# A change to a kernel

A Trainium2 kernel in raw Bass. Each change is traced through the code before it is run; then its result is given, and at the end why.

## The inputs

From the reference program:

~~~python
D_MODEL = 1024
BATCH = 1
SEQ = 1024
DEPTH = 2
DEC_BATCH = 8
DEC_SEQ = 8
PAST_LEN = 2048
PAGE_SIZE = 128
N_EVEN = (DEPTH + 1) // 2
N_ODD = DEPTH // 2
HEAD_DIM = 64
NSA_HEADS = 8
NSA_KV_HEADS = 2
NSA_GROUP = NSA_HEADS // NSA_KV_HEADS
CMP_BLOCK = 64
SEL_BLOCK = CMP_BLOCK
CMP_HIDDEN = 64
SEL_TOPK = 16
NSA_WINDOW = 512
SEL_FORCE = 1.0e4
SSM_HEADS = 8
SSM_HEAD_DIM = 64
SSM_D_INNER = SSM_HEADS * SSM_HEAD_DIM
SSM_GROUPS = 2
SSM_STATE = 128
SSM_CONV = 4
SSM_CHUNK = 128
SSM_CONV_DIM = SSM_D_INNER + 2 * SSM_GROUPS * SSM_STATE
SWA_HEADS = 16
SWA_KV_HEADS = 2
SWA_GROUP = SWA_HEADS // SWA_KV_HEADS
SWA_WINDOW = 128
FFN_HIDDEN = -(-8 * D_MODEL // (3 * 256)) * 256
Q_BLK = 128
RMS_EPS = 1e-6
NSA_WIDTH = NSA_HEADS * HEAD_DIM
NSA_KV_WIDTH = 2 * NSA_KV_HEADS * HEAD_DIM
EVEN_SPLITS = (NSA_WIDTH, NSA_KV_WIDTH, NSA_KV_WIDTH, NSA_KV_WIDTH, 3 * NSA_HEADS, SSM_D_INNER, SSM_CONV_DIM, SSM_HEADS)
EVEN_PROJ = sum(EVEN_SPLITS)
F32 = jnp.float32
~~~

The reference program's inputs, by name, type and shape:

~~~text
x_prompt: float32 [1, 1024, 1024]
x_sample: float32 [8, 8, 1024]
cache_nsa_cmp_kv: float32 [1, 160, 128, 2, 2, 64]
cache_nsa_slc_kv: float32 [1, 160, 128, 2, 2, 64]
state_nsa_win_kv: float32 [1, 8, 512, 2, 2, 64]
state_ssm: float32 [1, 8, 8, 64, 128]
state_ssm_conv: float32 [1, 8, 3, 1024]
state_swa_kv: float32 [1, 8, 128, 2, 2, 64]
page_table: int32 [8, 16]
norm_mix: float32 [2, 1024]
norm_ffn: float32 [2, 1024]
norm_final: float32 [1024]
w_in_even: float32 [1, 1024, 2848]
w_out_even: float32 [1, 1024, 1024]
cmp_pe_k: float32 [1, 64, 64]
cmp_w1_k: float32 [1, 64, 64, 64]
cmp_w2_k: float32 [1, 64, 64]
cmp_pe_v: float32 [1, 64, 64]
cmp_w1_v: float32 [1, 64, 64, 64]
cmp_w2_v: float32 [1, 64, 64]
ssm_conv_w: float32 [1, 4, 1024]
ssm_conv_b: float32 [1, 1024]
ssm_dt_bias: float32 [1, 8]
ssm_a_log: float32 [1, 8]
ssm_d: float32 [1, 8]
ssm_norm: float32 [1, 512]
w_in_odd: float32 [1, 1024, 1280]
w_out_odd: float32 [1, 1024, 1024]
swa_sinks: float32 [1, 16]
w_gate_up: float32 [2, 1024, 5632]
w_down: float32 [2, 2816, 1024]
~~~

## The kernel

This version passes the check below. Parts that the changes do not touch are left out, as marked.

~~~python
from contextlib import ExitStack
import numpy as np
import concourse.bass as bass
from concourse import mybir
F32 = mybir.dt.float32
F32R = mybir.dt.float32r
I32 = mybir.dt.int32
ALU = mybir.AluOpType
ACT = mybir.ActivationFunctionType
AX_X = mybir.AxisListType.X
P = 128
HALF = 64
D_MODEL = 1024
KC = D_MODEL // P
SEQ = 1024
NB = 8
DL = 8
TS = NB * DL
T = SEQ + TS
PT = SEQ // P
NT = PT + 1
PAST = 2048
PAGE = 128
NPAGE = PAST // PAGE
ALLPAGES = NB * NPAGE
HD = 64
G = 2
R0 = 4
R1 = 8
BLK = 64
NCB = PAST // BLK
PCB = SEQ // BLK
TOPK = 16
WIN0 = 512
WIN1 = 128
SH = 8
# ... lines 37 to 49 left out
SLOTS = 3
KVW = 3 * 256
KVG = KVW + 24
COL_KV = 512
COL_Z = COL_KV + KVG
COL_X = COL_Z + SX
COL_DT = COL_X + 1024
XPAD = CONV - 1
# ... lines 58 to 64 stand in the diff
def slopes(n):
    return 2.0 ** (-8.0 * np.arange(1, n + 1) / n)
def constants():
    f = np.float32
    c = {}
    p = np.arange(P)
# ... lines 71 to 75 left out
    dw = dist[:, SEQ - WIN0 - P:]
    c["bias_win"] = np.stack([np.where((dw >= 0) & (dw <= WIN0), -s0[g * R0] * dw, NEG) for g in range(G)], 1)
# ... lines 78 to 80 left out
    tc = np.arange(PT)[None, :, None] * P + p[:, None, None] - ((np.arange(PCB) + 1) * BLK - 1)[None, None]
# ... lines 82 to 85 left out
    b2, g, r, t = p // 64, p // 32 % 2, p // 8 % 4, p % 8
    sl = s0[g * R0 + r]
    c["dec_off"] = sl[:, None] * np.arange(BLK)[None]
    c["dec_blk"] = -sl[:, None] * (PAST + t[:, None] - BLK * np.arange(NCB)[None])
    dw = WIN0 + t[:, None] - np.arange(WIN0)[None]
    c["dec_win"] = np.where(dw <= WIN0, -sl[:, None] * dw, NEG)
    c["dec_cmp"] = -sl[:, None] * (PAST + t[:, None] - ((np.arange(NCB) + 1) * BLK - 1)[None])
    j = np.arange(TS)
    bp = np.arange(NB // 2)
    own = (j // DL)[None, None] == (2 * bp[None, :, None] + b2[:, None, None])
    dn = t[:, None, None] - (j % DL)[None, None]
    c["dec_new"] = np.where(own & (dn >= 0), -sl[:, None, None] * dn, NEG)
    q = 64 * b2 + 32 * g + t
    c["over_heads"] = (q[:, None] == q[None, :]) * 1.0
    c["earlier"] = np.broadcast_to(np.arange(NCB)[None, :] < np.arange(NCB)[:, None], (P, NCB, NCB)) * 1.0
    c["tok_rows"] = ((j[:, None, None]) == (DL * (2 * bp[None, :, None] + b2[None, None]) + t[None, None])) * 1.0
# ... lines 102 to 104 left out
    dw = WIN1 + t[:, None] - np.arange(WIN1)[None]
    c["swa_buf"] = np.where(dw <= WIN1, -sl1[:, None] * dw, NEG)
# ... lines 107 to 120 left out
INPUTS = ["x_prompt", "x_sample", "cache_nsa_cmp_kv", "cache_nsa_slc_kv", "state_nsa_win_kv", "state_ssm",
# ... lines 122 to 135 left out
        self.engine, self.sem, self.n = engine, sem, 0
# ... lines 137 to 140 left out
def build(nc, d, const):
    ctx = ExitStack()
    with ctx:
# ... lines 144 to 146 left out
        def sem(name):
            if name not in sems:
                sems[name] = ctx.enter_context(nc.semaphore(name))
            return sems[name]
        x0, h0, kv0, q0, z0, b0, w0 = 0, 8704, 17408, 24536, 28888, 33240, 42160
# ... lines 152 to 165 left out
        def at(start, *shape, parts=P):
            size = int(np.prod(shape))
            v = arena[0:parts, start:start + size]
            if len(shape) == 2:
                v = v.rearrange("p (a b) -> p a b", a=shape[0])
            if len(shape) == 3:
                v = v.rearrange("p (a b c) -> p a b c", a=shape[0], b=shape[1])
            if len(shape) == 4:
                v = v.rearrange("p (a b c e) -> p a b c e", a=shape[0], b=shape[1], c=shape[2])
            return v
# ... lines 176 to 197 left out
        peb = sb("peb", [P, 2])
# ... lines 199 to 206 left out
        table = sb("table", [1, ALLPAGES], I32)
        dtok = sb("dtok", [P, NT, 16])
        small = sb("small", [P, 64])
        ps = ctx.enter_context(nc.psum_tensor("ps", [P, 8, 512], F32))
        stage_end = sem("stage_end")
        w_split = sem("w_split")
        w_ready = [sem(f"w_ready{s}") for s in range(SLOTS)]
# ... lines 214 to 222 left out
        cmp_pages = d["cache_nsa_cmp_kv"][0].rearrange("n p a g e -> n p (a g e)")
        slc_pages = d["cache_nsa_slc_kv"][0].rearrange("n p a g e -> n p (a g e)")
# ... lines 225 to 243 left out
        PROJ0 = len(panels)
        def out_panel0(m):
            src = d["w_out_even"][0]
# ... lines 247 to 252 left out
        def out_panel1(m):
            src = d["w_out_odd"][0]
# ... lines 255 to 280 left out
        total = [0] * SLOTS
        for n, p in enumerate(panels):
            total[n % SLOTS] += 16 * len(p(wp[0]))
            w_count.append(total[n % SLOTS])
        class Engine:
            def __init__(self, e, ns, chain):
                self.e, self.ns, self.stage, self.panel, self.seen = e, ns, 0, 0, [0, 0]
                self.chain = Chain(e, sem(f"chain_{chain}"))
                self.count = {}
            def end_stage(self, name):
                assert STAGES[self.stage] == name, name
                self.stage += 1
                self.ns.drain().then_inc(stage_end, 1)
                self.e.wait_ge(stage_end, 4 * self.stage)
# ... lines 295 to 298 left out
            def next_panel(self):
                n = self.panel
                self.panel += 1
                self.e.wait_ge(w_ready[n % SLOTS], w_count[n])
                return wp[n % SLOTS]
            def free_panel(self, semaphore, value):
                panel_done.append((semaphore, value))
# ... lines 306 to 311 left out
            def unit_wait(self, s):
                self.seen[s] += 1
                self.e.wait_ge(unit_ready[s], self.seen[s])
        def f32(x):
            return x.bitcast(F32)
# ... lines 317 to 335 stand in the diff
        m_seg = at(b0, SH, P)
        m_eac = at(b0 + 1024, SH, P)
        m_cb = at(b0 + 2048, G, P)
        m_xdt = at(b0 + 2304, SH, HD)
        m_xw = at(b0 + 2816, SH, HD)
# ... lines 341 to 344 left out
        m_bd = [at(b0 + g * 1024, NB, SN, parts=TS) for g in range(G)]
        conv_pack = cst[:, 264:264 + XC * 27].rearrange("p (c k) -> p c k", c=XC)
        free_b = b0 + R0 * T
        loads = {
            "setup_in": [(ident[:], const["ident"]),
                         (rows84[0:16], d["norm_mix"].rearrange("l (c p) -> (l c) p", p=P)),
                         (rows84[16:32], d["norm_ffn"].rearrange("l (c p) -> (l c) p", p=P)),
                         (rows84[32:40], d["norm_final"].rearrange("(c p) -> c p", p=P)),
                         (rows84[40:44], d["ssm_norm"][0].rearrange("(c p) -> c p", p=P)),
                         (rows84[44:76], d["ssm_conv_w"][0].rearrange("k (c p) -> (k c) p", p=P)),
                         (rows84[76:84], d["ssm_conv_b"][0].rearrange("(c p) -> c p", p=P)),
# ... lines 356 to 360 left out
            "table_in": [(table[:], d["page_table"].rearrange("b n -> (b n)").rearrange("(a n) -> a n", a=1))],
        }
        block = ctx.enter_context(nc.Block())
        def load(e, name, after=None):
            if after:
                e.wait_ge(stage_end, END[after])
            for dst, src in loads[name]:
                e.dma_start(dst, src).then_inc(sem(name), 16)
        def loaded(e, name):
            e.wait_ge(sem(name), 16 * len(loads[name]))
        def setup_pe(pe, E):
            loaded(pe, "setup_in")
            pe.wait_ge(sem("ones_set"), 1)
            nc.tensor.transpose(ps[:, 0, 0:84], rows84, ident[0:84, 0:84])
# ... lines 375 to 377 left out
            nc.tensor.matmul(ps[:, 1, 0:1], sinkx, ones[0:1, 0:1], start=True, stop=True)\
                .then_inc(sem("setup_mm"), 1)
        def setup_dve(dve, E):
            nc.vector.memset(ones[:], 1.0).then_inc(sem("ones_set"), 1)
            nc.vector.memset(eps_c[:], EPS)
            loaded(dve, "setup_in")
            nc.vector.tensor_copy(sinkx.rearrange("p (h t) -> p h t", t=DL),
# ... lines 385 to 388 left out
            for h2 in range(2):
                half = slice(h2 * HD, (h2 + 1) * HD)
                nc.vector.tensor_copy(d_col[half, :], ps[half, 0, 144 + h2:152:2])
            nc.vector.tensor_copy(sink_col[:], ps[:, 1, 0:1])
        def setup_act(act, E):
# ... lines 394 to 437 stand in the diff
                        half = slice(b * HD, (b + 1) * HD)
                        rhs = hid[half, kv].rearrange("p (n g) -> p n g", g=G)[:, :, g]
                        mm = nc.tensor.matmul(ps[g * HD:(g + 1) * HD, 4 + 2 * kv + b, 0:ALLPAGES], w2[half, kv], rhs,
                                              start=True, stop=True)
            mm.then_inc(sem("blocks_mm"), 1)
            pe.wait_ge(sem("blocks_out"), 1)
            for b in range(NB):
                mm = nc.tensor.transpose(ps[0:NCB, b // 4, (b % 4) * P:(b % 4 + 1) * P], vcT[:, b * NCB:(b + 1) * NCB],
# ... lines 446 to 459 stand in the diff
                nc.vector.tensor_copy(kcT[:].rearrange("p (n b) -> p n b", b=2)[:, :, b], ps[:, 4 + b, 0:ALLPAGES])
                mm = nc.vector.tensor_copy(vcT.rearrange("p (n b) -> p n b", b=2)[:, :, b], ps[:, 6 + b, 0:ALLPAGES])
            mm.then_inc(sem("blocks_out"), 1)
            dve.wait_ge(sem("blocks_mm"), 2)
            for h in range(2):
                nc.vector.tensor_copy(vc[:, 4 * h:4 * h + 4, :], ps[0:NCB, h].rearrange("p (b c) -> p b c", b=4))
        def tile_n(i):
            return P if i < PT else TS
        def load_sp(sp):
            sp.wait_ge(stage_end, END["cache"])
            for i in range(NT):
                if i >= 2:
                    sp.wait_ge(sem("x_used"), i - 1)
                src = d["x_prompt"][0, i * P:(i + 1) * P] if i < PT else d["x_sample"].rearrange("b t n -> (b t) n")
                sp.dma_start(xin[i % 2][0:tile_n(i)], src).then_inc(sem(f"x_in{i % 2}"), 16)
# ... lines 475 to 492 left out
        def load_act(act, E):
            for i in range(NT):
                n = tile_n(i)
                act.wait_ge(sem("x_used"), i + 1)
                nc.scalar.copy(xT[:, 4:8, i * P:i * P + n],
# ... lines 498 to 500 left out
        def norm_pe(pe, E, N):
            for c in range(0, N["n"], 2):
                pe.wait_ge(sem("norm_pair"), E.after("norm_pair") + 1)
                for s, (a, b) in enumerate(SPLIT):
# ... lines 505 to 508 left out
        def norm_act(act, E, N):
            for c in range(N["n"]):
                nc.scalar.activation(N["sq"](c), N["src"](c), ACT.Square).then_inc(sem("norm_sq"), 1)
            act.wait_ge(sem("norm_mm"), E.after("norm_mm") + 1)
            for s, (a, b) in enumerate(SPLIT):
                i = nc.scalar.activation(rs_flat[:, a:b], ps[:, s, 0:b - a], ACT.Ln, scale=1.0 / N["width"], bias=eps_c[:])
            E.chain(i)
            nc.scalar.activation(rs_flat, rs_flat, ACT.Exp, scale=-0.5).then_inc(sem("norm_rstd"), 1)
            if N["split"]:
                for c in range(N["n"]):
                    act.wait_ge(sem("norm_raw"), E.after("norm_raw") + 1)
                    nc.scalar.copy(h_hi[c][:], h_raw[:, c]).then_inc(sem("norm_hi"), 1)
# ... lines 521 to 584 left out
        def proj0_out(E, which, scaled, copy):
            for u, (kind, c) in enumerate(EVEN):
# ... lines 587 to 589 left out
                E.unit_wait(which)
                for j, (a, b) in enumerate(SPLIT):
                    src = ps[0:SH if kind == "dt" else P, 3 * which + j, 0:b - a]
# ... lines 593 to 604 left out
                i.then_inc(unit_free[which], 1)
# ... lines 606 to 670 left out
        def store(e, dst, src):
            stores[0] += 1
            e.dma_start(dst, src).then_inc(stored, 16)
# ... lines 674 to 697 left out
        def conv_act(act, E):
            act.wait_ge(sem("conv_stored"), 32)
            for c in range(XC):
                for out, taps in conv_taps(c):
                    i = nc.scalar.activation(out, taps[0], ACT.Identity, scale=cols[:, CONV_W + c:CONV_W + c + 1],
                                             bias=cols[:, CONV_B + c:CONV_B + c + 1])
# ... lines 704 to 864 left out
        def ssm_act(act, E):
# ... lines 866 to 879 left out
            for b in range(NB):
# ... lines 881 to 883 left out
                nc.scalar.copy(s0t, ps[:, 5 + 2 * (b % 2)]).then_inc(sem("s0t_ready"), 1)
# ... lines 885 to 904 left out
        def cmp_sp(sp):
            load(sp, "cmp_bias_in", "ssm")
            sp.wait_ge(sem("w1c_zero"), 1)
            for kv, w in enumerate(("cmp_w1_k", "cmp_w1_v")):
                if kv:
                    sp.wait_ge(sem("w1c_used"), 1)
                for b in range(2):
                    sp.dma_start(w1c[b * BLK:(b + 1) * BLK, :, b * HD:(b + 1) * HD], d[w][0]).then_inc(sem("w1c_in"), 16)
        def cmp_pool(pool, E):
            nc.gpsimd.memset(w1c, 0.0).then_inc(sem("w1c_zero"), 1)
        def cmp_pe(pe, E):
            for kv in range(2):
                pe.wait_ge(sem("w1c_in"), 32 * (kv + 1))
# ... lines 918 to 924 left out
            for kv in range(2):
                for b in range(2):
                    for g in range(G):
                        half = slice(b * HD, (b + 1) * HD)
# ... lines 929 to 933 left out
            for i in range(PT):
                for r in range(R0):
                    for g in range(G):
                        o = (i * R0 + r) * PCB
                        half = slice(g * HD, (g + 1) * HD)
                        mm = nc.tensor.matmul(ps[:, 4 + g, o:o + PCB], qT[half, r, toks(i)], kcp[half],
# ... lines 940 to 945 left out
        def cmp_act(act, E):
            for kv in range(2):
                act.wait_ge(sem("w1c_used"), kv + 1)
                nc.scalar.activation(hid_p[:, kv], ps[:, kv, 0:PT * G], ACT.Gelu_apprx_tanh, bias=peb[:, kv:kv + 1])\
# ... lines 950 to 952 left out
        def cmp_dve(dve, E):
            v, ch = nc.vector, E.chain
# ... lines 955 to 960 left out
            loaded(dve, "cmp_bias_in")
# ... lines 962 to 982 left out
            for k in range(2):
                v.tensor_copy(pcT[:, 4 * k:4 * k + 4], ps[:, 6 + k].rearrange("p (i t) -> p i t", i=4))
        kS, kW = at(h0, 1, T)[:, 0], at(h0 + T, 1, T)[:, 0]
        bias_s = at(h0 + 2 * T, G, SEQ)
        bias_w = at(h0 + 2 * T + 2048, G, WIN0 + P)
# ... lines 988 to 994 stand in the diff
        def key_tiles(u):
            _, i, _, br = UNITS[u]
            n = i + 1 if br == 0 else min(i + 1, WIN0 // P + 1)
            return i + 1 - n, n
        groups, first_group = [], []
# ... lines 1000 to 1004 left out
        def attn_pe(pe, E):
            for k, (dst0, col) in enumerate(((0, 256), (3, 512))):
# ... lines 1007 to 1014 left out
            for step in range(n_units + 5):
                if step < n_units:
# ... lines 1017 to 1021 left out
                    half = slice(g * HD, (g + 1) * HD)
                    keys = (kS, kW)[br]
                    for a in range(0, n * P, 512):
                        b = min(a + 512, n * P)
                        mm = nc.tensor.matmul(ps[:, 2 * (u % 2) + a // 512, 0:b - a], qT[half, r, toks(i)],
                                              keys[half, j0 * P + a:j0 * P + b], start=True, stop=True)
# ... lines 1028 to 1061 left out
        def copy_groups(e, copy, u, which):
            for k in range(first_group[u], first_group[u + 1]):
                _, j, n = groups[k]
                if k % 2 == which:
# ... lines 1066 to 1068 left out
                    copy(pt2[u % 2][:, j:j + n], ps[:, 4 + k % 2, 0:n * P].rearrange("p (j t) -> p j t", j=n))\
                        .then_inc(sem(f"at_copied{which}"), 1)
        def attn_dve(dve, E):
# ... lines 1072 to 1076 left out
            def finish(ri):
# ... lines 1078 to 1084 left out
                o, bank = ob[ri % 2], ps[:, 6 + ri % 2]
# ... lines 1086 to 1088 left out
                for br in range(2):
                    for g in range(G):
                        k = g * 2 + br
                        ins = v.scalar_tensor_tensor(out=o[:, g], in0=bank[:, k * HD:(k + 1) * HD],
# ... lines 1093 to 1097 left out
            for step in range(n_units + 5):
                if step < n_units:
# ... lines 1100 to 1105 left out
                    bias = (bias_s, bias_w)[br]
# ... lines 1107 to 1111 left out
                    v.tensor_tensor_reduce(sp3[u % 3][:, 0:n],
                                           ps[:, 2 * (u % 2):2 * (u % 2) + 2].rearrange("p b c -> p (b c)")[:, 0:n],
                                           bias[:, g, bias.shape[2] - n:], -1.0, -NEG, ALU.add, ALU.min,
# ... lines 1115 to 1119 left out
            v.tensor_copy(knew[:, 0], kS[:, SEQ:])
            ch(v.tensor_copy(knew[:, 1], kW[:, SEQ:]))
            ch(v.memset(qbd[:], 0.0))
            for g in range(G):
                half = slice(g * HD, (g + 1) * HD)
                v.tensor_copy(qbd[half, :, g * 32:(g + 1) * 32].rearrange("p b (r t) -> p b r t", r=R0),
                              qT[half, :, SEQ:].rearrange("p r (b t) -> p b r t", b=NB))
        def attn_act(act, E):
            act.wait_ge(sem("kt_tr"), 2)
            nc.scalar.copy(kW, ps[:, 3:6].rearrange("p b c -> p (b c)")[:, 0:T]).then_inc(sem("kt_w"), 1)
            n_units = len(UNITS)
            def out(ri):
                r, i = UNITS[4 * ri][:2]
                act.wait_ge(sem("at_ot"), ri + 1)
                nc.scalar.copy(oN[:, r, toks(i)], ps[:, 6 + ri % 2, 384:512]).then_inc(sem("at_oT"), 1)
            for step in range(n_units + 5):
                if step < n_units:
# ... lines 1137 to 1141 left out
                        act.wait_ge(sem("at_o"), u // 4 - 1)
                    nc.scalar.activation(sp3[u % 3][:, 0:n], sp3[u % 3][:, 0:n], ACT.Exp, scale=-1.0,
                                         bias=negm[:, u % 4:u % 4 + 1], accum_out=den8[:, s:s + 1])\
                        .then_inc(sem("at_exp"), 1)
                if 2 <= step < n_units + 2:
                    copy_groups(act, nc.scalar.copy, step - 2, 1)
# ... lines 1148 to 1167 stand in the diff
                           (pick, const["gate_pick"]), (dec_win, const["dec_win"]),
                           (earlier, const["earlier"].rearrange("p a b -> p (a b)"))]
        NEW_S = kvt[0:TS, PT, 256:512]
        NEW_W = kvt[0:TS, PT, 512:768]
        dgroups = []
        for bp in range(NB // 2):
            for b in (2 * bp, 2 * bp + 1):
                dgroups += [("k", bp, b, j) for j in range(4)] + [("kw", bp, b, 0)]
# ... lines 1176 to 1192 stand in the diff
                part = slice(b % 2 * HD, (b % 2 + 1) * HD)
                nc.tensor.matmul(ps[part, 0, b // 2 * NCB:(b // 2 + 1) * NCB], qbd[:, b], kcT[:, b * NCB:(b + 1) * NCB],
                                 start=True, stop=True)
            for bp in range(NB // 2):
                mm = nc.tensor.matmul(ps[:, 1, bp * 24:(bp + 1) * 24], tok_rows[:, bp], gates[0:TS, PT],
                                      start=True, stop=True)
            mm.then_inc(sem("dt_c"), 1)
            pe.wait_ge(sem("dt_pc"), 1)
            nc.tensor.matmul(ps[:, 2, 0:P], over, pc.rearrange("p b n -> p (b n)"), start=True, stop=True)\
# ... lines 1202 to 1204 left out
                if k >= 2:
                    pe.wait_ge(sem(f"dt_cp{k % 2}"), k // 2)
                return ps[:, 6 + k % 2]
            def copied(k):
                for j in (k - 1, k):
                    pe.wait_ge(sem(f"dt_cp{j % 2}"), j // 2 + 1)
# ... lines 1211 to 1222 stand in the diff
                    if b2 == 0:
                        pe.wait_ge(sem("dt_sel"), 1)
                        if bp:
                            pe.wait_ge(sem("dt_out"), bp)
                    part = slice(b2 * HD, (b2 + 1) * HD)
# ... lines 1228 to 1231 left out
                    nc.tensor.matmul(ps[part, 5, 0:TS], qbd[:, b], knew[:, 0], start=True, stop=True)
                    nc.tensor.matmul(ps[part, 5, TS:2 * TS], qbd[:, b], knew[:, 1], start=True, stop=True)\
                        .then_inc(sem("dt_qk"), 1)
                pe.wait_ge(sem("dt_p"), bp + 1)
                for j in range(6):
                    bank = group(k)
                    k += 1
                    if j < 5:
                        for i in range(4):
                            src = ds[:, 8 * j + 2 * i:8 * j + 2 * i + 2].rearrange("p a b -> p (a b)") if j < 4 \
                                else dw[:, i * P:(i + 1) * P]
                            mm = nc.tensor.transpose(bank[:, i * P:(i + 1) * P], src, ident[:])
                    else:
                        nc.tensor.transpose(bank[0:TS, 0:P], ds[:, NCB], ident[:])
                        nc.tensor.transpose(bank[0:TS, P:2 * P], dw[:, WIN0:], ident[:])
                        mm = nc.tensor.transpose(bank[0:NCB, 2 * P:3 * P], pc[:, bp], ident[:])
                    mm.then_inc(sem("dt_tr"), 1)
                copied(k - 1)
                for b2 in range(2):
                    b = 2 * bp + b2
                    c = slice(b2 * HD, (b2 + 1) * HD)
# ... lines 1253 to 1259 stand in the diff
                    mm = nc.tensor.matmul(out, NEW_W[:, P:], ptx[:, 1, c], start=False, stop=True)
                mm.then_inc(sem("dt_pv"), 1)
        def dec_copies(e, copy, which, kinds, bp, b=None):
            for k, (kind, gp, gb, j) in enumerate(dgroups):
                if k % 2 != which or kind not in kinds or gp != bp or (b is not None and gb != b):
# ... lines 1265 to 1268 left out
                if kind[0] == "p" and bp:
                    e.wait_ge(sem("dt_pv"), bp)
                bank = ps[:, 6 + k % 2]
                b4 = bank.rearrange("p (a b) -> p a b", a=4)
                if kind == "k":
                    i = copy(kts[:, 4 * j:4 * j + 4], b4)
                elif kind == "kw":
                    i = copy(ktw, b4)
                elif kind == "p":
                    i = copy(pts[:, 4 * j:4 * j + 4], b4)
                elif kind == "pw":
                    i = copy(ptw, b4)
                else:
                    copy(ptx[:, 0:2], b4[0:TS, 0:2])
                    i = copy(ptx[0:NCB, 2], bank[0:NCB, 2 * P:3 * P])
                i.then_inc(sem(f"dt_cp{which}"), 1)
        def dec_act(act, E):
            act.wait_ge(sem("dt_cs"), 1)
            nc.scalar.activation(pc, pc, ACT.Exp).then_inc(sem("dt_ce"), 1)
            for bp in range(NB // 2):
                dec_copies(act, nc.scalar.copy, 1, ("k", "kw"), bp)
                act.wait_ge(sem("dt_ms"), bp + 1)
                nc.scalar.activation(ds, ds, ACT.Exp, scale=-1.0, bias=small[:, 0:1], accum_out=small[:, 2:3])
                act.wait_ge(sem("dt_mw"), bp + 1)
                nc.scalar.activation(dw, dw, ACT.Exp, bias=small[:, 1:2], accum_out=small[:, 3:4])\
                    .then_inc(sem("dt_e"), 1)
                dec_copies(act, nc.scalar.copy, 1, ("p", "pw", "px"), bp)
        def dec_dve(dve, E):
            v, ch = nc.vector, E.chain
            loaded(dve, "dec_in")
# ... lines 1299 to 1303 left out
            ch(v.tensor_reduce(grow, gp.rearrange("p b (h k) -> p b k h", k=3), AX_X, ALU.add))
            ch(v.tensor_tensor(pc, ps[:, 0, 0:P].rearrange("p (b n) -> p b n", b=4),
                               dec_cmp.unsqueeze(1).to_broadcast([P, 4, NCB]), ALU.add))
            ch(v.tensor_reduce(m4, pc, AX_X, ALU.max))
            v.tensor_tensor(pc, pc, m4.unsqueeze(2).to_broadcast([P, 4, NCB]), ALU.subtract).then_inc(sem("dt_cs"), 1)
            dve.wait_ge(sem("dt_ce"), 1)
            ch(v.tensor_reduce(d4, pc, AX_X, ALU.add))
            ch(v.reciprocal(d4, d4))
            v.tensor_tensor(pc, pc, d4.unsqueeze(2).to_broadcast([P, 4, NCB]), ALU.mult).then_inc(sem("dt_pc"), 1)
            dve.wait_ge(sem("dt_c"), 2)
            ch(v.tensor_copy(imp, ps[:, 2, 0:P].rearrange("p (b n) -> p b n", b=4)))
            for bp in range(NB // 2):
                other = imp[:, bp].unsqueeze(1).to_broadcast([P, NCB, NCB])
# ... lines 1317 to 1329 left out
            for bp in range(NB // 2):
# ... lines 1331 to 1345 left out
                v.tensor_scalar(dw, dw, small[:, 5:6], None, ALU.mult).then_inc(sem("dt_p"), 1)
                dec_copies(dve, v.tensor_copy, 0, ("p", "pw", "px"), bp)
                dve.wait_ge(sem("dt_pv"), bp + 1)
                for b2 in range(2):
                    for g in range(G):
                        half = slice(g * HD, (g + 1) * HD)
# ... lines 1352 to 1372 left out
        def split_unit(pe, E, s, chunks, w_of, rhs_of, first_of_stage=False):
# ... lines 1374 to 1388 left out
        def pool_split(pool, E, count):
            for _ in range(count):
# ... lines 1391 to 1393 left out
                nc.gpsimd.tensor_tensor(w_lo[n % SLOTS][:], w, f32(w_hi[n % SLOTS][:]), ALU.subtract).then_inc(w_split, 1)
# ... lines 1395 to 1416 left out
        def ffn_act(act, E):
            for f, e in FGROUPS:
                for k in range(f, e):
# ... lines 1420 to 1425 left out
                    nc.scalar.copy(a_hi[k - f][:], a_raw[:, k - f]).then_inc(sem("hidden_hi"), 1)
# ... lines 1427 to 1450 left out
        def proj1_out(E, ns, which, scaled, copy):
            token_major_out(E, ns, copy, which, [256], kvt1)
            for r in range(R1):
# ... lines 1454 to 1456 left out
                E.unit_wait(which)
                for j, (a, b) in enumerate(SPLIT):
                    i = scaled(qT1[:, r, a:b], ps[:, 3 * which + j, 0:b - a], HD ** -0.5)
                i.then_inc(unit_free[which], 1)
# ... lines 1461 to 1469 left out
        def swa_pe(pe, E):
# ... lines 1471 to 1476 left out
            for step in range(n_units + 4):
                if step < n_units:
# ... lines 1479 to 1481 left out
                    for k in range(4):
                        i, g = 2 * i2 + k // 2, k % 2
                        half = slice(g * HD, (g + 1) * HD)
# ... lines 1485 to 1526 left out
        def swa_copy(e, copy, u, ii):
# ... lines 1528 to 1530 left out
            src = ps[:, 4 + ii].rearrange("p (k t) -> p k t", k=4)
            dst = pt1[u % 2][:, 4 * ii:4 * ii + 4]
            if U1[u][1] == 0 and ii == 0:
                src, dst = src[:, 1::2], dst[:, 1::2]
            copy(dst, src).then_inc(sem(f"sw_copied{ii}"), 1)
        def swa_dve(dve, E):
# ... lines 1537 to 1541 left out
            for step in range(n_units + 3):
                if step < n_units:
# ... lines 1544 to 1549 left out
                    bias = bias1[:, 2 * r:2 * r + 2]
# ... lines 1551 to 1583 left out
        def swa_act(act, E):
            n_units = len(U1)
            for step in range(n_units + 4):
                if step < n_units:
# ... lines 1588 to 1593 left out
                    for k in range(4):
                        i = nc.scalar.activation(s1[u % 2][:, k], s1[u % 2][:, k], ACT.Exp,
                                                 bias=neg1[u % 2][:, k:k + 1], accum_out=dn[:, k:k + 1])
# ... lines 1597 to 1643 left out
        def swa_dec_dve(dve, E):
            v, ch = nc.vector, E.chain
            ch(v.memset(qbd1, 0.0))
            for g in range(G):
                half = slice(g * HD, (g + 1) * HD)
# ... lines 1649 to 1677 left out
            for k in range(2):
                for g in range(G):
                    half = slice(g * HD, (g + 1) * HD)
                    src = ps[half, 2 + k].rearrange("p (b g r t) -> p b g r t", b=4, g=G, r=R1)[:, :, g]
# ... lines 1682 to 1700 left out
        def store_copy(e, copy, which):
            for i in range(NT):
# ... lines 1703 to 1706 left out
                copy(yo[i % 2][0:n, which * 512:(which + 1) * 512], ps[0:n, 2 * (i % 2) + which])\
                    .then_inc(sem(f"y_half{which}"), 1)
# ... lines 1709 to 1722 left out
        def norm(n, src, dst, g0, width, sq=None, split=False):
# ... lines 1724 to 1763 left out
        def _(dve):
            E = Engine(dve, nc.vector, "dve")
            body = {"setup": setup_dve, "cache": cache_dve, "load": load_dve, "proj0": proj0_dve, "prep": prep_dve,
                    "conv": conv_dve, "ssm": ssm_dve, "cmp": cmp_dve, "attn": attn_dve, "dec": dec_dve,
# ... lines 1768 to 1779 left out
        def _(pool):
            E = Engine(pool, nc.gpsimd, "pool")
            body = {"cache": cache_pool, "prep": prep_pool, "ssm": ssm_pool, "cmp": cmp_pool, "swa": swa_pool}
            for name in STAGES:
                if name in ("ffn0", "ffn1"):
                    E.panel = len(panels) - N_FFN if name == "ffn1" else PROJ0 + 4
                    pool_split(pool, E, SLOTS)
                    norm_pool(pool, E, NORMS[name])
                    pool_split(pool, E, N_FFN - SLOTS)
# ... lines 1789 to 1795 left out
        def _(sp):
            sent = [0]
            def weights(upto):
                while sent[0] < upto:
                    n = sent[0]
                    if n >= SLOTS:
                        sp.wait_ge(*panel_done[n - SLOTS])
                    for dst, src in panels[n](wp[n % SLOTS]):
                        sp.dma_start(dst, src).then_inc(w_ready[n % SLOTS], 16)
                    sent[0] += 1
            load(sp, "setup_in")
            load(sp, "table_in")
            loaded(sp, "table_in")
            cache_sp(sp)
            weights(SLOTS)
# ... lines 1811 to 1822 stand in the diff
            weights(n + 5 + SLOTS)
            load(sp, "dec1_in", "proj1")
            load(sp, "new1_in", "swa")
            weights(len(panels))
            store_sp(sp)
# ... lines 1828 to 1849 left out
~~~

## The check

Each version is built for the chip and then run in the instruction-level simulator with its race detector on. The run must end, and the outputs must be finite and agree with the reference within bounds. A version can fail by a data race, a semaphore race, a deadlock, NaN or inf, wrong values, a read of memory that it has not written, or a refusal by the build. The simulator fills memory that was never written with NaN and refuses most reads of bytes that still belong to an earlier tile.

## Change 1, to the kernel above

~~~diff
--- before.py
+++ after.py
@@ -58,7 +58,7 @@
 XS0 = XPAD + SEQ
 XW = XS0 + NB * (XPAD + DL)
 ARENA = 48304
-PG = 32
+LD = 8
 STAGES = ["setup", "cache", "load", "proj0", "prep", "conv", "ssm", "cmp", "attn", "dec", "out0", "ffn0",
           "proj1", "swa", "swa_dec", "out1", "ffn1", "store"]
 END = {name: 4 * (n + 1) for n, name in enumerate(STAGES)}
@@ -317,19 +317,20 @@
         def gain(kind, l=0):
             return {"mix": KC * l, "ffn": 2 * KC + KC * l, "final": 4 * KC, "ssm": 5 * KC}[kind]
         CONV_W, CONV_B = 44, 76
-        PGC = PG + 1
-        xg = [at(h0 + s * PGC * 256, PGC, 256) for s in range(2)]
-        w1b = [at(h0 + 2 * PGC * 256 + s * BLK * P, BLK, P) for s in range(2)]
-        hid = at(x0, 2, NPAGE * NB * G)
-        vcT = at(x0 + 512, 1, NB * NCB)[:, 0]
+        CP = ALLPAGES + 1
+        EH = BLK // 2
+        xg = at(0, CP, 256)
+        w1b = [at(CP * 256 + s * EH * P, EH, P) for s in range(2)]
+        hid = at(CP * 256 + 2 * EH * P, 2, ALLPAGES * G)
+        vcT = at(CP * 256 + 2 * EH * P + 2 * ALLPAGES * G, 1, NB * NCB)[:, 0]
         xin = [at(kv0 + s * D_MODEL, D_MODEL, 1)[:, :, 0] for s in range(2)]
         dtraw = rstd[0:SH].rearrange("p a b -> p (a b)")[:, 0:T]
         acum = dtraw
         hv = [at(h0 + i * T, 1, T, parts=SH)[:, 0] for i in range(6)]
         conv_in = at(h0 + 6 * T, 1, 1024, parts=NB * XPAD)[:, 0]
         conv_out = at(h0 + 7 * T, 1, 1024, parts=(NB + 1) * XPAD)[:, 0]
-        rows84 = at(x0, 1, P, parts=84)[:, 0]
-        sinkx = at(x0 + P, 1, P, parts=1)[:, 0]
+        rows84 = at(w0, 1, P, parts=84)[:, 0]
+        sinkx = at(w0 + P, 1, P, parts=1)[:, 0]
         cst = sqr[:].rearrange("p a b -> p (a b)")
         causal, causal8 = cst[:, 0:128], cst[0:TS, 128:192]
         own_seq, last_tok = cst[0:TS, 192:200], cst[0:TS, 200:264]
@@ -394,44 +395,43 @@
             loaded(act, "setup_in")
             E.chain(nc.scalar.activation(head_c[:, 2:3], head_c[:, 1:2], ACT.Exp))
             nc.scalar.mul(head_c[:, 2:3], head_c[:, 2:3], -1.0)
-        NG = ALLPAGES // PG
-        NCOL = PGC * G
+        def page_loads(e, pool_view, slot, first, semaphore):
+            pages = [e.value_load(table[0:1, first + i:first + i + 1], min_val=0, max_val=159) for i in range(LD)]
+            for i, page in enumerate(pages):
+                e.dma_start(slot(i), pool_view[bass.ds(page, 1)].rearrange("a p n -> p (a n)")).then_inc(semaphore, 16)
+        def cache_pages(e, which):
+            for first in range(which * LD, ALLPAGES, 2 * LD):
+                page_loads(e, cmp_pages, lambda i: xg[:, first + i], first, sem(f"pages_in{which}"))
         def cache_sp(sp):
-            for kv, (w, pe_) in enumerate((("cmp_w1_k", "cmp_pe_k"), ("cmp_w1_v", "cmp_pe_v"))):
+            sp.wait_ge(sem("w1_zero"), 2)
+            for kv, pe_ in enumerate(("cmp_pe_k", "cmp_pe_v")):
                 for b in range(2):
-                    half = slice(b * BLK, (b + 1) * BLK)
-                    sp.wait_ge(sem("w1_zero"), 2)
-                    sp.dma_start(w1b[kv][half, :, b * HD:(b + 1) * HD], d[w][0]).then_inc(sem("w1_in"), 16)
-                    for s in range(2):
-                        for g in range(G):
-                            c = kv * P + g * HD
-                            sp.dma_start(xg[s][half, PG, c:c + HD], d[pe_][0]).then_inc(sem("pe_in"), 16)
-            for n in range(NG):
-                if n >= 2:
-                    sp.wait_ge(sem("hid_mm"), 2 * (n - 1))
-                for j in range(0, PG, 8):
-                    pages = [sp.value_load(table[0:1, n * PG + j + i:n * PG + j + i + 1], min_val=0, max_val=159)
-                             for i in range(8)]
-                    for i, page in enumerate(pages):
-                        sp.dma_start(xg[n % 2][:, j + i, :], cmp_pages[bass.ds(page, 1)].rearrange("a p n -> p (a n)"))\
-                            .then_inc(sem(f"pages_in{n % 2}"), 16)
+                    for g in range(G):
+                        sp.dma_start(xg[b * BLK:(b + 1) * BLK, ALLPAGES, kv * P + g * HD:kv * P + (g + 1) * HD], d[pe_][0])\
+                            .then_inc(sem("pe_in"), 16)
+            cache_pages(sp, 0)
+            for q in range(4):
+                if q >= 2:
+                    sp.wait_ge(sem("w1_used"), q - 1)
+                w = d[("cmp_w1_k", "cmp_w1_v")[q // 2]][0][:, (q % 2) * EH:(q % 2 + 1) * EH]
+                for b in range(2):
+                    sp.dma_start(w1b[q % 2][b * BLK:(b + 1) * BLK, :, b * HD:(b + 1) * HD], w)\
+                        .then_inc(sem(f"w1_in{q % 2}"), 16)
         def cache_pool(pool, E):
-            for kv in range(2):
-                nc.gpsimd.memset(w1b[kv][:], 0.0).then_inc(sem("w1_zero"), 1)
+            for w in w1b:
+                nc.gpsimd.memset(w, 0.0).then_inc(sem("w1_zero"), 1)
         def cache_pe(pe, E):
-            pe.wait_ge(sem("w1_in"), 64)
-            pe.wait_ge(sem("pe_in"), 16 * 16)
-            for n in range(NG):
-                pe.wait_ge(sem(f"pages_in{n % 2}"), 16 * PG * (n // 2 + 1))
-                if n >= 2:
-                    pe.wait_ge(sem("hid_out"), 2 * (n - 1))
-                for kv in range(2):
-                    for e in range(HD):
-                        mm = nc.tensor.matmul(ps[:, 2 * (n % 2) + kv, 0:NCOL], w1b[kv][:, e, :],
-                                              xg[n % 2][:, :, kv * P + e:(kv + 1) * P:HD],
-                                              start=e == 0, stop=e == HD - 1)
-                    mm.then_inc(sem("hid_mm"), 1)
-            pe.wait_ge(sem("hid_out"), 2 * NG)
+            pe.wait_ge(sem("pe_in"), 16 * 8)
+            for which in range(2):
+                pe.wait_ge(sem(f"pages_in{which}"), 16 * ALLPAGES // 2)
+            for q in range(4):
+                pe.wait_ge(sem(f"w1_in{q % 2}"), 32 * (q // 2 + 1))
+                for e in range(EH):
+                    c = q // 2 * P + q % 2 * EH + e
+                    mm = nc.tensor.matmul(ps[:, q // 2, 0:CP * G], w1b[q % 2][:, e, :], xg[:, :, c:c // P * P + P:HD],
+                                          start=q % 2 == 0 and e == 0, stop=q % 2 == 1 and e == EH - 1)
+                mm.then_inc(sem("w1_used"), 1)
+            pe.wait_ge(sem("hid_out"), 2)
             for kv in range(2):
                 for b in range(2):
                     for g in range(G):
@@ -446,14 +446,13 @@
                                          ident[:])
             mm.then_inc(sem("blocks_mm"), 1)
         def cache_act(act, E):
-            for n in range(NG):
-                for kv in range(2):
-                    bank = ps[:, 2 * (n % 2) + kv]
-                    act.wait_ge(sem("hid_mm"), 2 * n + kv + 1)
-                    if n == 0:
-                        E.chain(nc.scalar.copy(peb[:, kv:kv + 1], bank[:, PG * G:PG * G + 1]))
-                    nc.scalar.activation(hid[:, kv, n * PG * G:(n + 1) * PG * G], bank[:, 0:PG * G],
-                                         ACT.Gelu_apprx_tanh, bias=peb[:, kv:kv + 1]).then_inc(sem("hid_out"), 1)
+            loaded(act, "table_in")
+            cache_pages(act, 1)
+            for kv in range(2):
+                act.wait_ge(sem("w1_used"), 2 * kv + 2)
+                E.chain(nc.scalar.copy(peb[:, kv:kv + 1], ps[:, kv, ALLPAGES * G:ALLPAGES * G + 1]))
+                nc.scalar.activation(hid[:, kv], ps[:, kv, 0:ALLPAGES * G], ACT.Gelu_apprx_tanh, bias=peb[:, kv:kv + 1])\
+                    .then_inc(sem("hid_out"), 1)
         def cache_dve(dve, E):
             dve.wait_ge(sem("blocks_mm"), 1)
             for b in range(2):
@@ -988,7 +987,8 @@
         sp3 = [at(h0 + 2 * T + 3328 + k * 1024, 1, 1024)[:, 0] for k in range(3)]
         pt2 = [at(free_b + 1536 + k * 1024, 8, P) for k in range(2)]
         ob = [at(free_b + 3584 + k * P, G, HD) for k in range(2)]
-        knew = at(free_b + 3840, 2, TS)
+        after_s = free_b + 6208 + NPAGE * 256
+        knew = at(after_s + 144, 2, TS)
         negm, den8, scal = small[:, 0:4], small[:, 8:16], small[:, 16:24]
         loads["bias_in"] = [(bias_s, const["bias_slc"]), (bias_w, const["bias_win"])]
         UNITS = [(r, i, g, br) for r in range(R0) for i in range(PT) for g in range(G) for br in range(2)]
@@ -1148,20 +1148,21 @@
                 if step >= 9 and step % 4 == 1:
                     out(step // 4 - 2)
             out(n_units // 4 - 1)
-        rs = [at(h0 + s * 4096, NPAGE, 256) for s in range(2)]
+        rs_places = [at(h0, NPAGE, 256), at(h0 + 4096, NPAGE, 256), at(free_b + 2112, NPAGE, 256), at(free_b + 6208, NPAGE, 256)]
+        rs = [rs_places[(b + 3) % 4] for b in range(NB)]
+        ptx, pc = at(h0 + 8192, 3, P, parts=TS), at(h0 + 8576, NB // 2, NCB)
         kts, ktw = at(kv0, NPAGE, P), at(kv0 + 2048, 4, P)
         rw = [at(kv0 + 2560 + s * 1024, 4, 256) for s in range(2)]
         dec_cmp, dec_blk = at(kv0 + 4608, 1, NCB)[:, 0], at(kv0 + 4640, 1, NCB)[:, 0]
         dec_off, dec_new = at(kv0 + 4672, 1, BLK)[:, 0], at(kv0 + 4736, NB // 2, TS)
         over, tok_rows = at(kv0 + 4992, 1, P)[:, 0], at(kv0 + 5120, NB // 2, P, parts=TS)
         pick, dec_win = at(kv0 + 5632, 1, 24)[:, 0], at(kv0 + 5656, 1, WIN0)[:, 0]
-        pts, ptw, ptx = at(q0, NPAGE, P), at(q0 + 2048, 4, P), at(q0 + 2560, 3, P, parts=TS)
-        earlier = at(q0 + 2944, 1, NCB * NCB)[:, 0]
-        imp, selb = at(q0 + 3968, NB // 2, NCB), at(q0 + 4096, NB // 2, NCB + 1)
-        grow = at(q0 + 4228, NB // 2, 3)
+        pts, ptw = at(q0, NPAGE, P), at(q0 + 2048, 4, P)
+        dw = at(q0 + 2560, 1, WIN0 + TS)[:, 0]
+        earlier = at(q0 + 3136, 1, NCB * NCB)[:, 0]
+        imp, selb = at(q0 + 4160, NB // 2, NCB), at(after_s, NB // 2, NCB + 1)
+        grow = at(after_s + 132, NB // 2, 3)
         ds = at(free_b, NCB + 1, BLK)
-        dw = at(free_b + 2112, 1, WIN0 + TS)[:, 0]
-        pc = at(free_b + 2688, NB // 2, NCB)
         ra, rb = at(free_b, NCB, NCB), at(free_b + 1024, NCB, NCB)
         loads["dec_in"] = [(dec_cmp, const["dec_cmp"]), (dec_blk, const["dec_blk"]), (dec_off, const["dec_off"]),
                            (dec_new, const["dec_new"]), (over, const["over_heads"]), (tok_rows, const["tok_rows"]),
@@ -1176,17 +1177,20 @@
             dgroups += [("p", bp, 0, j) for j in range(4)] + [("pw", bp, 0, 0), ("px", bp, 0, 0)]
         def dec_sp(sp):
             load(sp, "dec_in", "attn")
-            for b in range(NB):
-                if b >= 2:
-                    sp.wait_ge(sem("dt_pv"), b // 2)
-                sp.dma_start(rw[b % 2], d["state_nsa_win_kv"][0, b].rearrange("(j p) a g e -> p j (a g e)", p=P))\
-                    .then_inc(sem(f"raw_in{b % 2}"), 16)
-                for j in range(0, NPAGE, 8):
-                    o = b * NPAGE + j
-                    pages = [sp.value_load(table[0:1, o + i:o + i + 1], min_val=0, max_val=159) for i in range(8)]
-                    for i, page in enumerate(pages):
-                        sp.dma_start(rs[b % 2][:, j + i, :], slc_pages[bass.ds(page, 1)].rearrange("a p n -> p (a n)"))\
-                            .then_inc(sem(f"raw_in{b % 2}"), 16)
+            for bp in range(NB // 2):
+                if bp >= 2:
+                    sp.wait_ge(sem("dt_pv"), bp - 1)
+                for b in (2 * bp, 2 * bp + 1):
+                    if b:
+                        dec_pages(sp, b)
+                if bp:
+                    sp.wait_ge(sem("dt_pv"), bp)
+                for b in (2 * bp, 2 * bp + 1):
+                    sp.dma_start(rw[b % 2], d["state_nsa_win_kv"][0, b].rearrange("(j p) a g e -> p j (a g e)", p=P))\
+                        .then_inc(sem(f"win_in{b % 2}"), 16)
+        def dec_pages(sp, b):
+            for j in range(0, NPAGE, LD):
+                page_loads(sp, slc_pages, lambda i: rs[b][:, j + i, :], b * NPAGE + j, sem(f"seq_in{b % 4}"))
         def dec_pe(pe, E):
             loaded(pe, "dec_in")
             for b in range(NB):
@@ -1211,12 +1215,13 @@
             for bp in range(NB // 2):
                 for b2 in range(2):
                     b = 2 * bp + b2
-                    pe.wait_ge(sem(f"raw_in{b2}"), 16 * (NPAGE + 1) * (bp + 1))
+                    pe.wait_ge(sem(f"seq_in{b % 4}"), 16 * NPAGE * (b // 4 + 1))
+                    pe.wait_ge(sem(f"win_in{b2}"), 16 * (bp + 1))
                     for j in range(5):
                         bank = group(k)
                         k += 1
                         for i in range(4):
-                            src = rs[b2][:, 4 * j + i, 0:P] if j < 4 else rw[b2][:, i, 0:P]
+                            src = rs[b][:, 4 * j + i, 0:P] if j < 4 else rw[b2][:, i, 0:P]
                             mm = nc.tensor.transpose(bank[:, i * P:(i + 1) * P], src, ident[:])
                         mm.then_inc(sem("dt_tr"), 1)
                     copied(k - 1)
@@ -1253,7 +1258,7 @@
                     out = ps[:, 5, P + b2 * HD:P + (b2 + 1) * HD]
                     nc.tensor.matmul(out, vc[:, b], ptx[0:NCB, 2, c], start=True, stop=False)
                     for j in range(NPAGE):
-                        nc.tensor.matmul(out, rs[b2][:, j, P:], pts[:, j, c], start=False, stop=False)
+                        nc.tensor.matmul(out, rs[b][:, j, P:], pts[:, j, c], start=False, stop=False)
                     nc.tensor.matmul(out, NEW_S[:, P:], ptx[:, 0, c], start=False, stop=False)
                     for j in range(4):
                         nc.tensor.matmul(out, rw[b2][:, j, P:], ptw[:, j, c], start=False, stop=False)
@@ -1811,12 +1816,14 @@
             load_sp(sp)
             weights(PROJ0)
             load(sp, "prep_in", "proj0")
-            weights(PROJ0 + SLOTS)
             load(sp, "ssm_in", "prep")
             load(sp, "ssm_state_in", "conv")
             cmp_sp(sp)
             load(sp, "bias_in", "cmp")
+            sp.wait_ge(stage_end, END["proj0"])
+            dec_pages(sp, 0)
             dec_sp(sp)
+            sp.wait_ge(stage_end, END["dec"])
             n = PROJ0 + 4 + N_FFN
             weights(n + 5)
             load(sp, "bias1_in", "ffn0")
~~~

### Trace

1. The diff, in order.
- `PG` goes and `LD = 8` comes.
- Cache buffers: `xg` becomes one buffer at arena 0. `w1b` becomes two half-weight buffers. `hid` and `vcT` move. `rows84` and `sinkx` move to `w0`.
- The cache stage uses `pages_in0/1`, `w1_in0/1`, `w1_used`, `pe_in`, `hid_out`, and banks 0 and 1. Half of the pages are issued by ACT.
- `knew` moves to `after_s + 144`.
- Dec: four `rs_places`; `ptx`, `pc`, `dw`, `earlier`, `imp`, `selb` and `grow` move; `raw_in` splits into `seq_in0..3` and `win_in0/1`.
- SP: `weights(PROJ0 + SLOTS)` is removed, `dec_pages(sp, 0)` is issued early, and a wait for END["dec"] precedes the later weights.

2. Cache layout, in 4-byte elements. CP = 129, so `xg` is 0..33024. The `w1b` buffers are 33024..37120 and 37120..41216. `hid` is 41216..41728 and `vcT` 41728..41984. `w0` is 42160, so `weights(SLOTS)`, issued while the cache stage computes, misses all of them if the weight slots lie at w0..48304. The definition of `wp` is left out; 48304 - 42160 = 6144 fits three slots of 2048. No overlap.

3. Can a weight DMA land on `rows84` at `w0` before setup has read it? SP reaches `weights(SLOTS)` only after `cache_sp`, which opens with `sp.wait_ge(sem("w1_zero"), 2)`. Those increments come from Pool's cache body, and Pool enters it after `self.e.wait_ge(stage_end, 4 * self.stage)` for setup. ACT's `cache_pages(act, 1)` also follows that barrier. Closed.

4. Page coverage. SP with which = 0 takes first = 0, 16, ..., 112: 8 groups of 8, 64 pages. ACT takes 8, 24, ..., 120: 64 pages. Each `pages_in` reaches 1024, and PE waits for 16 * 128 // 2 = 1024, the full total, so completion order is irrelevant. The lambda over `first` is called inside the same trip. ACT waits for `table_in` itself before loading registers. The Trainium skill's DMA page makes ACT a legal hardware-descriptor issuer, and these are plain copies.

5. The positional row. Slot 128 receives kv * b * g = 8 DMAs, and PE waits for 128. Both partition halves and columns 0..255 are covered. No unwritten byte of `xg` is read.

6. Weight halves. q = 0 and q = 1 are issued at once, 32 increments each on their own semaphore. q = 2 waits `w1_used` >= 1 and refills buffer 0; q = 3 waits >= 2. PE waits 32, 32, 64, 64. Could q = 2 increments meet the wait for 32? They are issued only after q = 0 matmuls finished, which had seen 32. The off-diagonal blocks stay zero because each refill writes the same two diagonal blocks. Is each DMA shape right? The destination half is [64, 32, 64], and the source slices dim 1 of the tensor that formerly filled [64, 64, 64]. They agree. Clean.

7. Matmul indices. q = 0: c = 0..31; q = 1: 32..63; q = 2: 128..159; q = 3: 160..191. For c = 191 the slice is 191:256:64, giving 191 and 255, both heads. N = 129 * 2 = 258, 1032 bytes, one bank. Start is set at q 0 and q 2, stop at the end of q 1 and q 3. Groups are in banks 0 and 1 and never open together in one bank, so the accumulation bits hold.

8. ACT evacuation. kv = 0 waits `w1_used` >= 2 and reads bank 0 while PE writes bank 1; kv = 1 waits 4. Column 256 is the positional row for g = 0. The chain orders the `peb` copy before Gelu. `hid_out` reaches 2, which PE awaits before using `hid` and later overwriting banks 0 and 1 with transposes. ACT's DMAs precede its `w1_used` waits, and nothing those DMAs need waits on ACT, so there is no cycle.

9. Dec layout. T = 1088, free_b = 33240 + 4352 = 37592. Place 2 is 39704..43800, place 3 is 43800..47896. `after_s` = 47896: `selb` takes 132 to 48028, `grow` 12 to 48040, `knew` 128 from 48040 to 48168, below 48304. `ds` ends at 37592 + 2112 = 39704, exactly at place 2. `ptx` is h0 + 8192..8576, `pc` h0 + 8576..8704, ending at kv0. In q0: `dw` 2560..3136, `earlier` 3136..4160, `imp` 4160..4288, under 4352. All disjoint.

10. The end of place 2, place 3 and `knew` lie in the weight slots. Is any weight in flight there? The only sends before dec are `weights(PROJ0)`, consumed in proj0. The later `weights(n + 5)` comes after `sp.wait_ge(stage_end, END["dec"])`. Panels from PROJ0 onward are first used in out0, so holding them back starves no earlier stage.

11. `dec_pages(sp, 0)` runs during attn. SP has passed `load(sp, "bias_in", "cmp")`, so cmp has ended. Attn's printed buffers end at free_b + 3840 plus `knew` at 48040; `sp3` ends at h0 + 8576. Place 3 at 43800..47896 meets none. `knew` is written in attn and read in dec across the barrier.

12. Dec slots, `rs[b] = rs_places[(b + 3) % 4]`: b = 0 place 3, 1 place 0, 2 place 1, 3 place 2, 4 place 3. Trip bp = 0 issues b = 1, then windows 0 and 1. Trip bp = 1 issues pages 2 and 3 into fresh places after attn ended, waits `dt_pv` >= 1, then sends windows 2 and 3. Trip bp = 2 waits >= 1 for pages 4 and 5, which replace 0 and 1. Trip bp = 3 waits >= 2 for 6 and 7, which replace 2 and 3. Each overwrite follows the last PE read, since `dt_pv` is on the pair's last matmul.

13. Counts: `seq_in{b % 4}` is awaited at 256 for b < 4 and 512 after. The second batch is issued only after `dt_pv`, so no mixed counting. `win_in` is awaited at 16 * (bp + 1), with its next DMA behind `dt_pv` >= bp. Deadlock question: PE pair 1 needs pages 2 and 3 and windows 2 and 3, all issued once pair 0 ends; pair 3's windows wait only for pair 2. No cycle.

14. Unprinted uses: the ends of some ssm stores and some dec scratch are left out, so a tenant of free_b + 3968..4568 cannot be excluded.

15. Weighing: no fault stands. The riskiest new access is the early DMA of sequence 0 into 43800..47896, weight-slot memory. It is closed by the removal of `weights(PROJ0 + SLOTS)`, the in-order wait for END["cmp"], and the END["dec"] wait before the next weights. The forecast is a pass.

Verdict before the run: it passes the check (chance of passing: 84 in 100).

### Result

The version passed the check.

## Why change 1 passed

A near version failed with a data race:

~~~text
RaceCondition: Single-core race (core 0)
READ(table) without proper synchronization with prior op WRITE(table) that updates table_in to 16, but this READ only waited on table_in >= 0. The prior op is SDMA packets on HWDGE queue of SP (qSPDynamicHW) engines 0 (#15 on engine 0).
Prior Instruction I-23006 :  SP DMACopy out=[dt.int32@table_set:[[128, 1], [1, 128]]] in=[dt.int32@in_page_table_set:[[128, 1], [1, 128]]] queue=qSPDynamicHW mode=Copy oob_is_err=True cce_op=AluOpType.bypass single_packet=False ant_dge_precooked=True  update:S[table_in]+=16
[cut]
~~~

From that version to this one:

~~~diff
--- before.py
+++ after.py
@@ -330,6 +330,6 @@
         conv_in = at(h0 + 6 * T, 1, 1024, parts=NB * XPAD)[:, 0]
         conv_out = at(h0 + 7 * T, 1, 1024, parts=(NB + 1) * XPAD)[:, 0]
-        rows84 = at(x0, 1, P, parts=84)[:, 0]
-        sinkx = at(x0 + P, 1, P, parts=1)[:, 0]
+        rows84 = at(w0, 1, P, parts=84)[:, 0]
+        sinkx = at(w0 + P, 1, P, parts=1)[:, 0]
         cst = sqr[:].rearrange("p a b -> p (a b)")
         causal, causal8 = cst[:, 0:128], cst[0:TS, 128:192]
@@ -447,4 +447,5 @@
             mm.then_inc(sem("blocks_mm"), 1)
         def cache_act(act, E):
+            loaded(act, "table_in")
             cache_pages(act, 1)
             for kv in range(2):
~~~

`loaded(act, "table_in")` holds the most easily broken new access. ACT now issues 64 of the 128 cache pages, and `page_loads` opens with `e.value_load(table[0:1, ...])`. SP writes `table` by DMA and waits for it in `loaded(sp, "table_in")`, but that wait holds only SP's own stream. The setup barrier does not help: it shows that the engines ended setup, and setup waits on `setup_in`, not on `table_in`.

The near version lacks ACT's wait. It also keeps `rows84` and `sinkx` at `x0`, which the message does not concern. Its message reports a read of `table` that "only waited on table_in >= 0" against the `table` DMA, which raises the semaphore to 16. The reader's engine is cut off, but SP had already waited, and of the lines that differ only ACT's wait concerns `table_in`, so the reader is a `value_load` on ACT.

The deciding rule comes from the message and the DMA page of the Trainium skill: data has landed only at the full completion count, and a read must be ordered after it. With the line, ACT waits for 16.

The other new risks close as well. Each `pages_in` semaphore is awaited at its full 1024, `w1_used` guards the weight refills, and `dt_pv` guards the reuse of the sequence slots. The wait on `END["dec"]` keeps later panels off memory that dec still uses.

The trace in hindsight. The forecast was right. Step 4 decided it: it names ACT's own wait for `table_in` before the register loads, though step 15 ranks another access as riskiest.

Step 10 is false in "The only sends before dec are `weights(PROJ0)`": `weights(SLOTS)` is also sent, right after `cache_sp(sp)`. Its panels are those from 0 to SLOTS - 1, sent with the cache stage, so the conclusion stands.

Steps 2 and 10 rest on left-out lines for `wp` and for which panels out0 uses, and step 3 on Pool's stage loop. Step 14 leaves unprinted scratch open. The pass settles these doubts for the simulator; it does not settle the chip.

To carry over. When page loads are split onto a second issuing engine, check that, before its first register load, this engine waits for the full completion count of the DMA that fills the index table, or for a signal that the first engine gives after its own wait for it; the first engine's wait alone does not cover it.
